# A change to a kernel

A Trainium2 kernel in raw Bass. Each change is traced through the code before it is run; then its result is given, and at the end why.

## The inputs

From the reference program:

~~~python
D_MODEL = 1024
BATCH = 1
SEQ = 512
DEPTH = 2
CHUNK = 64
N_A_LAYERS = DEPTH // 2
N_B_LAYERS = DEPTH - N_A_LAYERS
MLA_HEADS = 8
Q_LORA = 384
KV_LORA = 256
NOPE_DIM = 128
ROPE_DIM = 64
V_DIM = 128
ROPE_THETA = 10000.0
Q_BLOCK = 128
B_HEADS = 16
B_HEAD_DIM = 64
LEFT_CHUNKS = 8
BAND = (LEFT_CHUNKS + 1) * CHUNK
MAX_REL = 256
REL_TABLE = MAX_REL + CHUNK
D_FF = -(-8 * D_MODEL // (3 * 256)) * 256
EPS = 1e-6
DEPTH_2 = 1
N_HEADS = 8
HEAD_DIM = 64
N_KV_GROUPS = 2
HEADS_PER_GROUP = N_HEADS // N_KV_GROUPS
ATTN_WIDTH = N_HEADS * HEAD_DIM
KV_WIDTH = N_KV_GROUPS * HEAD_DIM
CMP_BLOCK = 32
CMP_STRIDE = 16
CMP_HIDDEN = 128
SEL_BLOCK = 64
SEL_TOP = 16
WINDOW = 512
Q_CHUNK = 64
FORCE_BONUS = 1.0e4
NEG_INF = -1.0e30
CONV_CH = 512
CONV_WIDTH = 31
FFN_DIM = 2816
FFN_CONV_WIDTH = 3
NORM_EPS = 1e-6
IN_SIZES = (ATTN_WIDTH, KV_WIDTH, KV_WIDTH, KV_WIDTH, KV_WIDTH, KV_WIDTH, KV_WIDTH,
            3 * N_HEADS, 2 * CONV_CH, 2 * D_MODEL)
N_IN = sum(IN_SIZES)
def setup_inputs(seed=0):
    out = dict(first_inputs(seed))
    for name, value in second_inputs(seed + 1).items():
        if name != "x":
            out[name + "_2"] = value
    return out
def setup_inputs(seed=0):
    import zlib
    import numpy as np
    out = dict(_drawn_inputs(seed))
    spreads = {}
    factors = {'norm1_g_2': 4.783,
     'cmp_pe_k_2': 8.0,
     'cmp_pe_v_2': 7.585,
     'cmp_k_w1_2': 5.377,
     'cmp_k_w2_2': 5.47,
     'conv_dw_b_2': 8.0,
     'conv_ln_g_2': 5.845,
     'conv_ln_b_2': 22.098,
     'norm2_g_2': 2.827,
     'ffn_dw_b_2': 7.447}
    for name, (base, spread) in spreads.items():
        noise = np.random.default_rng([zlib.crc32(name.encode()), seed]).standard_normal(out[name].shape)
        drawn = base * np.exp(spread * noise) if base else spread * noise
        out[name] = __import__('jax').numpy.asarray(drawn.astype(out[name].dtype))
    for name, factor in factors.items():
        out[name] = (out[name] * factor).astype(out[name].dtype)
    return out
~~~

## The kernel

This version passes the check below. Parts that the changes do not touch are left out, as marked.

~~~python
import numpy as np
import concourse.bass as bass
from concourse import mybir
from concourse.alu_op_type import AluOpType as ALU
F32 = mybir.dt.float32
F32R = mybir.dt.float32r
I32 = mybir.dt.int32
ACT = mybir.ActivationFunctionType
AX = mybir.AxisListType
P = 128
T = 512
D = 1024
KD = D // P
FF = 2816
KF = FF // P
QL, KVL = 384, 256
HEADS_A, NOPE, ROPE = 8, 128, 64
PAIRS_B = 8
PAIRS_C = 4
QT = T // P
# ... lines 21 to 27 left out
HUGE = 3.0e38
# ... lines 29 to 31 left out
    at = 0
# ... lines 33 to 37 left out
def weight_units(w):
# ... lines 39 to 48 left out
    def plan():
# ... lines 50 to 53 left out
        for p in range(HEADS_A // 2):
            h0, h1 = 2 * p, 2 * p + 1
            q = lambda h: [("mla_uq", k, [(h * 192, h * 192 + 128)]) for k in range(3)]
            kn = lambda h: [("mla_ukv", k, [(h * 256, h * 256 + 128)]) for k in range(2)]
            v = lambda h: [("mla_ukv", k, [(h * 256 + 128, h * 256 + 256)]) for k in range(2)]
            qr = [("mla_uq", k, [(h * 192 + 128, h * 192 + 192) for h in (h0, h1)]) for k in range(3)]
# ... lines 60 to 72 left out
        c0 = 512 + 6 * 128 + 24
# ... lines 74 to 109 left out
    at, where = 0, {}
# ... lines 111 to 125 left out
        at, n = CONST_AT[name]
# ... lines 127 to 145 left out
class Signal:
    def __init__(self, nc, name, unit=1):
        self.sem, self.unit, self.value, self.after, self.known = nc.alloc_semaphore(name), unit, 0, {}, False
    def done(self, *keys):
        self.value += self.unit
        for key in keys:
            self.after[key] = self.value
        return self.sem, self.unit
    def at(self, key):
        return self.sem, self.after[key] if self.known else 1
# ... lines 156 to 158 left out
    def wait_ge(self, sem, value):
        return self
    def then_inc(self, sem, value):
        return self
# ... lines 163 to 166 left out
def build(nc, x_in, pos_in, stream, gains_in, consts_in, rel_in, w1_in, out):
    n_units = weight_units(None)[0]
    KB = 1024
# ... lines 170 to 172 left out
    HH, HL = X + 16 * KB, X + 32 * KB
    WR = X + 48 * KB
    Y = WR + 24 * KB
    R = Y + 16 * KB
# ... lines 177 to 186 left out
    oh = sb("oh", [P, KD, T], R, F32R)
    ol = sb("ol", [P, KD, T], R + 16 * KB, F32R)
    R2 = R + 32 * KB
    cqh = sb("cqh", [P, 5, T], R2, F32R)
    cql = sb("cql", [P, 5, T], R2 + 10 * KB, F32R)
    krope = sb("krope", [P, T], R2 + 20 * KB)
    cosT = sb("cosT", [P, T], R2 + 22 * KB)
    sinT = sb("sinT", [P, T], R2 + 24 * KB)
    probsA = [sb(f"probsA{j}", [P, 1280], R2 + 26 * KB + 5 * KB * j) for j in range(2)]
    swapA = sb("swapA", [P, T], R2 + 36 * KB)
    maskA = sb("maskA", [P, T], R2 + 38 * KB)
    qn = [[sb(f"qn{b}{e}", [P, T], HH + 2 * KB * (2 * b + e)) for e in range(2)] for b in range(2)]
    kn = [[sb(f"kn{b}{e}", [P, T], HH + 8 * KB + 2 * KB * (2 * b + e)) for e in range(2)] for b in range(2)]
    vA = [[sb(f"vA{b}{e}", [P, QT, P], HH + 16 * KB + 2 * KB * (2 * b + e)) for e in range(2)] for b in range(2)]
    qr = [sb(f"qr{b}", [P, T], HH + 24 * KB + 2 * KB * b) for b in range(2)]
    PT = sb("PT", [P, QT, T], Y)
    vtmp = sb("vtmp", [P, T], Y + 8 * KB)
# ... lines 204 to 210 left out
    PTB = [sb(f"PTB{h}", [P, 1280], Y + 5 * KB * h) for h in range(2)]
    vtmpB = sb("vtmpB", [P, T], Y + 10 * KB)
# ... lines 213 to 224 left out
    tmp = [sb(f"tmp{j}", [P, T], C + 2 * KB * j) for j in range(8)]
    rs = [sb(f"rs{j}", [P, T], C + 16 * KB + 2 * KB * ((j + 2) % 3)) for j in range(3)]
# ... lines 227 to 233 left out
    stat = sb("stat", [P, 64], C3)
# ... lines 235 to 243 left out
    bank = [nc.alloc_psum_tensor(f"bank{j}", [P, T], F32) for j in range(8)]
# ... lines 245 to 249 left out
    ident, ones = cc("ident"), cc("ones")
# ... lines 251 to 259 left out
    proj, summed = Signal(nc, "projected"), Signal(nc, "summed")
    scored, turned, mixed = Signal(nc, "scored"), Signal(nc, "transposed"), Signal(nc, "mixed")
    high, squared, expd = Signal(nc, "high_part"), Signal(nc, "squared"), Signal(nc, "exponent")
    spread, made = Signal(nc, "transposed_copied"), Signal(nc, "function_applied")
    evicted, low, stats = Signal(nc, "evicted"), Signal(nc, "low_part"), Signal(nc, "statistic")
    normed, joined, formed = Signal(nc, "normalised"), Signal(nc, "joined"), Signal(nc, "vector_formed")
# ... lines 266 to 273 left out
    def round_unit(e):
        u = turn["act"]
        turn["act"] += 1
        if u >= n_units:
            return
        e.wait_ge(*raw_in[u % 2].at(u))
        if u >= 2:
            e.wait_ge(*proj.at(("unit", u - 2)))
        e.activation(whi[u % 2][:, :], raw[u % 2][:, :], ACT.Copy).then_inc(*w_hi.done(u))
# ... lines 283 to 287 left out
    def next_unit(e):
        u = turn["pe"]
        turn["pe"] += 1
        e.wait_ge(*w_lo.at(u))
        return u
    def product(e, u, blk, o, h, l, first, last):
        wh, wl = (w[u % 2][:, blk * P:(blk + 1) * P] for w in (whi, wlo))
        e.matmul(o, wh, h, start=first, stop=False)
        e.matmul(o, wh, l, start=False, stop=False)
        return e.matmul(o, wl, h, start=False, stop=last)
    def project(e, bk, hb, lb, key, ks=KD):
# ... lines 299 to 301 left out
        mm.then_inc(*proj.done(key, ("unit", u)))
    SPOT = {0: (0, 0), 2: (0, 128), 1: (1, 0), 3: (2, 0)}
    ORDER = (0, 2, 1, 3)
    PO = {0: 0, 1: 128, 2: 384, 3: 768}
    GROUPS = ((0, (0, 2)), (1, (1,)), (2, (3,)))
    def W(t):
        return (t + 1) * P
    def pe_scores(e, g, n, pieces):
        b, tiles = GROUPS[g]
        for t in tiles:
            for i, (qf, kf) in enumerate(pieces):
                mm = e.matmul(bank[b][:, SPOT[t][1]:SPOT[t][1] + W(t)], qf[:, t * P:(t + 1) * P], kf[:, 0:W(t)],
                              start=i == 0, stop=i == len(pieces) - 1)
        mm.then_inc(*scored.done((n, g)))
    def dve_min(e, n, t, pb, st, bias, scale):
        b, c = SPOT[t]
        e.tensor_tensor_reduce(out=pb[:, PO[t]:PO[t] + W(t)], in0=bank[b][:, c:c + W(t)], in1=bias[:, T - W(t):T],
                               scale=-scale, scalar=HUGE, op0=ALU.add, op1=ALU.min,
                               accum_out=stat[:, st + t:st + t + 1]).then_inc(*stats.done((n, "min", t)))
    def dve_mins(e, n, pb, st, bias, scale):
        e.wait_ge(*scored.at((n, 0)))
        dve_min(e, n, 0, pb, st, bias, scale)
        dve_min(e, n, 2, pb, st, bias, scale)
        e.wait_ge(*scored.at((n, 1)))
        dve_min(e, n, 1, pb, st, bias, scale)
        e.wait_ge(*scored.at((n, 2)))
        dve_min(e, n, 3, pb, st, bias, scale)
    def act_exp(e, n, pb, st):
        for t in ORDER:
            r = pb[:, PO[t]:PO[t] + W(t)]
            e.wait_ge(*stats.at((n, "min", t)))
            e.activation(r, r, ACT.Exp, scale=-1.0, bias=stat[:, st + t:st + t + 1],
                         accum_out=stat[:, st + 4 + t:st + 5 + t]).then_inc(*expd.done((n, t)))
    def dve_normalise(e, n, pb, st, gate=None):
        r = stat[:, st + 8:st + 12]
        e.wait_ge(*expd.at((n, ORDER[-1])))
        e.reciprocal(r, stat[:, st + 4:st + 8]).then_inc(*stats.done((n, "inv")))
        e.wait_ge(*stats.at((n, "inv")))
        if gate is not None:
            e.tensor_tensor(r, r, gate, ALU.mult).then_inc(*stats.done((n, "gated")))
            e.wait_ge(*stats.at((n, "gated")))
        for t in ORDER:
            v = pb[:, PO[t]:PO[t] + W(t)]
            e.tensor_scalar(v, v, stat[:, st + 8 + t:st + 9 + t], None, ALU.mult).then_inc(*normed.done((n, t)))
# ... lines 346 to 349 left out
    def pe_transposes(e, n, tiles, pb, banks=(5, 6)):
        for t in tiles:
            b = turn_bank("turn_pe", banks)
            e.wait_ge(*normed.at((n, t)))
            if ("copied", b) in turn:
                e.wait_ge(*spread.at(turn["copied", b]))
            for k in range(t + 1):
                mm = e.transpose(bank[b][:, k * P:(k + 1) * P], pb[:, PO[t] + k * P:PO[t] + (k + 1) * P], ident)
            mm.then_inc(*turned.done((n, t)))
            turn["copied", b] = (n, t)
    def act_spread(e, n, tiles, banks=(5, 6)):
        for t in tiles:
            b = turn_bank("turn_act", banks)
            e.wait_ge(*turned.at((n, t)))
            e.activation(PT[:, 0:t + 1, t * P:(t + 1) * P], bank[b][:, 0:W(t)].rearrange("p (k c) -> p k c", c=P),
                         ACT.Copy).then_inc(*spread.done((n, t)))
    def pe_times_v(e, n, vf, r0, r1, first=True, last=True):
        e.wait_ge(*spread.at((n, ORDER[-1])))
        for k in range(QT):
            mm = e.matmul(bank[7][r0:r1, k * P:T], vf(k), PT[:, k, k * P:T], start=first and k == 0,
                          stop=last and k == QT - 1, skip_group_check=not (first and last))
        mm.then_inc(*mixed.done(n))
    def pe_token_major(e, n, src, banks=(5, 6)):
        b = turn_bank("turn_pe", banks)
        e.wait_ge(*evicted.at(n))
        if ("copied", b) in turn:
            e.wait_ge(*spread.at(turn["copied", b]))
        for t in range(QT):
            mm = e.transpose(bank[b][:, t * P:(t + 1) * P], src[:, t * P:(t + 1) * P], ident)
        mm.then_inc(*turned.done(n))
        turn["copied", b] = n
    def act_token_major(e, n, dst, banks=(5, 6)):
        b = turn_bank("turn_act", banks)
        e.wait_ge(*turned.at(n))
        e.activation(dst[:, :, :], bank[b][:, :].rearrange("p (k c) -> p k c", c=P), ACT.Copy).then_inc(*spread.done(n))
    def dve_scale(e, bk, r, dst, key):
        e.tensor_tensor(dst, bank[bk][:, :], r[:, :], ALU.mult).then_inc(*evicted.done(key))
    def act_square(e, dst, src, key):
        e.activation(dst[:, :], src, ACT.Square).then_inc(*squared.done(key))
    def pe_sum(e, bk, src, first, last, key):
        e.matmul(bank[bk][:, :], ones, src, start=first, stop=last).then_inc(*summed.done(key))
    def dve_mean(e, r, bk, n, key):
        e.wait_ge(*summed.at(key))
        e.tensor_scalar(r[:, :], bank[bk][:, :], 1.0 / n, EPS, ALU.mult, ALU.add).then_inc(*stats.done((key, "mean")))
    def act_root(e, r, key):
        e.wait_ge(*stats.at((key, "mean")))
        e.activation(r[:, :], r[:, :], ACT.Sqrt).then_inc(*made.done((key, "root")))
    def dve_inverse(e, r, key):
        e.wait_ge(*made.at((key, "root")))
        e.reciprocal(r[:, :], r[:, :]).then_inc(*stats.done((key, "inv")))
    def dve_low(e, lo, src, gain, hi, key):
        e.wait_ge(*high.at(key))
        e.scalar_tensor_tensor(lo, src, gain, hi.bitcast(F32), ALU.mult, ALU.subtract).then_inc(*low.done(key))
# ... lines 403 to 409 left out
    def dve_table(e, n):
# ... lines 411 to 415 left out
        elif n == 1:
            op = e.tensor_scalar(ang[:, :], ang[:, :], cc("inv"), None, ALU.mult)
        elif n in (2, 9):
            op = e.tensor_scalar(kk_[:, :], ang[:, :], float(1.0 / TWO_PI), 0.0 if n == 2 else 0.25, ALU.mult, ALU.add)
        elif n in (3, 10):
            op = e.tensor_scalar(kk_[:, :], kk_[:, :], MAGIC, None, ALU.add)
        elif n in (4, 11):
            op = e.tensor_scalar(kk_[:, :], kk_[:, :], -MAGIC, None, ALU.add)
        elif n in (5, 12):
            op = e.scalar_tensor_tensor(rr[:, :], kk_[:, :], -c1, ang[:, :], ALU.mult, ALU.add)
        elif n in (6, 13):
            op = e.scalar_tensor_tensor(rr[:, :], kk_[:, :], -c2, rr[:, :], ALU.mult, ALU.add)
        elif n in (7, 14):
            op = e.scalar_tensor_tensor(rr[:, :], kk_[:, :], -c3, rr[:, :], ALU.mult, ALU.add)
        elif n == 8:
            op = e.tensor_scalar(rr[:, :], rr[:, :], PI32, -PI32, ALU.min, ALU.max)
        elif n == 15:
            e.tensor_scalar(rr[:, :], rr[:, :], float(np.pi / 2), None, ALU.add).then_inc(*formed.done("quarter"))
            e.wait_ge(*formed.at("quarter"))
            op = e.tensor_scalar(rr[:, :], rr[:, :], PI32, -PI32, ALU.min, ALU.max)
        elif n == 16:
            op = e.tensor_scalar(sinT[:, :], sinT[:, :], cc("sgn"), None, ALU.mult)
        op.then_inc(*formed.done(("table", n)))
    def latents_pe(e):
        u = next_unit(e)
        for k in range(KD):
            e.wait_ge(*low.at(("pre0", k)))
            mm = product(e, u, k, bank[0][:, :], hh[:, k, :], hl[:, k, :], k == 0, k == KD - 1)
            if k == KD - 1:
                mm.then_inc(*proj.done(("a", 0), ("unit", u)))
            e.wait_ge(*squared.at(("x", k)))
            pe_sum(e, 7, tmp[k % 2][:, :], k == 0, k == KD - 1, ("x", k))
        for m in range(1, 5):
# ... lines 449 to 452 left out
            if m == 4:
                e.wait_ge(*stats.at((("x", 7), "mean")))
# ... lines 455 to 459 left out
    def latents_act(e):
# ... lines 461 to 463 left out
        e.dma_start(maskA[:, :], consts_in[:, n_fixed:n_fixed + T]).then_inc(*mask_got.done(0))
        e.dma_start(rel[:, 255:575], rel_in).then_inc(*rel_got.done(0))
        round_unit(e)
        e.wait_ge(*gains_got.at(0))
        e.wait_ge(*consts_got.at(0))
        for k in range(KD):
            if k == 4:
                round_unit(e)
            if k % 4 == 0:
                e.wait_ge(*x_got[k // 4].at(0))
            e.activation(hh[:, k, :], x[:, k, :], ACT.Copy, scale=gg("pre0", k)).then_inc(*high.done(("pre0", k)))
# ... lines 475 to 481 left out
        round_unit(e)
        for m in range(5):
            if m:
                round_unit(e)
# ... lines 486 to 489 left out
            e.activation(cqh[:, m, :], tmp[2 + m % 4][:, :], ACT.Copy, scale=g).then_inc(*high.done(("a", m)))
# ... lines 491 to 495 left out
            if m == 0:
                e.wait_ge(*formed.at(("table", 15)))
                e.activation(cosT[:, :], rr[:, :], ACT.Sin).then_inc(*made.done("cos"))
        e.wait_ge(*formed.at("rel_ends"))
        e.dma_start(rel_dram, rel[:, :]).then_inc(*rel_put.done(0))
        round_unit(e)
    def latents_dve(e):
        e.wait_ge(*gains_got.at(0))
        e.wait_ge(*consts_got.at(0))
        tables = iter(range(17))
        for k in range(KD):
            dve_low(e, hl[:, k, :], x[:, k, :], gg("pre0", k), hh[:, k, :], ("pre0", k))
            if k < 7:
                dve_table(e, next(tables))
                dve_table(e, next(tables))
        dve_mean(e, rs[0], 7, D, ("x", 7))
        dve_table(e, next(tables))
        dve_inverse(e, rs[0], ("x", 7))
        e.wait_ge(*stats.at((("x", 7), "inv")))
        for m in range(5):
            if m == 3:
                dve_mean(e, rs[1], 6, QL, ("a", 2))
                dve_inverse(e, rs[1], ("a", 2))
            e.wait_ge(*proj.at(("a", m)))
            if m == 4:
                e.wait_ge(*squared.at(("a", 0)))
            dve_scale(e, m % 3, rs[0], tmp[2 + m % 4][:, :], ("a", m))
            dve_low(e, cql[:, m, :], tmp[2 + m % 4][:, :], gg("gq", m) if m < 3 else gg("gkv", m - 3), cqh[:, m, :], ("a", m))
            if m < 2:
                dve_table(e, next(tables))
        e.wait_ge(*rel_got.at(0))
        e.tensor_scalar(rel[:, 255:575], rel[:, 255:575], float(CHUNK) ** 0.5, None, ALU.mult).then_inc(*formed.done("rel"))
        e.wait_ge(*formed.at("rel"))
        e.tensor_copy(rel[:, 0:255], rel[:, 255:256].to_broadcast([16, 255])).then_inc(*formed.done("rel_far"))
        e.tensor_copy(rel[:, 575:640], rel[:, 574:575].to_broadcast([16, 65])).then_inc(*formed.done("rel_ends"))
    SCALE_A = float(NOPE + ROPE) ** -0.5
    NA = HEADS_A // 2
    def rope_act(e, key, src):
        for a in range(4):
            b = a ^ 1
            e.activation(swapA[32 * a:32 * a + 32, :], src[32 * b:32 * b + 32, :], ACT.Copy).then_inc(*made.done((key, "swap", a)))
    def rope_dve(e, key, src, dst):
        e.wait_ge(*made.at((key, "swap", 3)))
        e.tensor_tensor(swapA[:, :], swapA[:, :], sinT[:, :], ALU.mult).then_inc(*formed.done((key, "sin")))
# ... lines 540 to 729 stand in the diff
    def add_square(e, key, m):
        e.wait_ge(*squared.at((key, m)))
        if m > 1:
            e.wait_ge(*formed.at((key, "sq", m - 1)))
        e.tensor_tensor(tmp[7][:, :], tmp[7][:, :], tmp[m % 2][:, :], ALU.add).then_inc(*formed.done((key, "sq", m)))
    def square_tile(e, key, m, src):
        if m >= 3:
            e.wait_ge(*formed.at((key, "sq", m - 2)))
        act_square(e, tmp[m % 2] if m else tmp[7], src, (key, m))
    def token_root_pe(e, key):
        fill_clock(e, 2)
        e.wait_ge(*formed.at((key, "sq", KD - 2)))
        for t in range(QT):
            e.matmul(bank[7][:, t:t + 1], tmp[7][:, t * P:(t + 1) * P], ones[:, 0:1], start=t == 0, stop=False,
                     skip_group_check=True)
        e.wait_ge(*squared.at((key, KD - 1)))
        for t in range(QT):
            mm = e.matmul(bank[7][:, t:t + 1], tmp[(KD - 1) % 2][:, t * P:(t + 1) * P], ones[:, 0:1], start=False,
                          stop=t == QT - 1, skip_group_check=True)
        mm.then_inc(*summed.done((key, "tokens")))
        fill_clock(e, 2)
        e.wait_ge(*formed.at((key, "diagonal")))
        e.matmul(bank[7][:, :], ones, tmp[7][:, :], start=True, stop=True).then_inc(*summed.done((key, "inverse")))
        fill_clock(e, 2)
    def token_root_act(e, key, src):
        e.activation(stat[:, 28:29], cc("eps"), ACT.Sqrt).then_inc(*made.done((key, "table")))
        square_tile(e, key, KD - 1, src)
        e.wait_ge(*summed.at((key, "tokens")))
        e.activation(stat[:, 12:16], bank[7][:, 0:QT], ACT.Sqrt, scale=1.0 / D, bias=cc("eps"))\
            .then_inc(*made.done((key, "root")))
    def token_root_dve(e, key):
        e.wait_ge(*made.at((key, "root")))
        e.reciprocal(stat[:, 12:16], stat[:, 12:16]).then_inc(*stats.done((key, "tokens")))
        e.wait_ge(*stats.at((key, "tokens")))
        e.tensor_tensor(tmp[7][:, :].rearrange("p (t c) -> p t c", t=QT), ident.unsqueeze(1).to_broadcast([P, QT, P]),
                        stat[:, 12:16].unsqueeze(2).to_broadcast([P, QT, P]), ALU.mult).then_inc(*formed.done((key, "diagonal")))
    def out_pe(e, key):
        e.wait_ge(*low.at(("A", NA - 1, 1) if key == "oA" else ("B", PAIRS_B - 1)))
        for m in range(KD):
            if m >= 2:
                e.wait_ge(*evicted.at((key, m - 2)))
            project(e, m % 2, oh, ol, (key, m))
        token_root_pe(e, key)
    def out_act(e, key):
        for m in range(KD):
            round_unit(e)
# ... lines 776 to 786 left out
    def join_pe(e, key, bk, out_key):
        u = next_unit(e)
        for k in range(KD):
            e.wait_ge(*low.at((key, k)))
            mm = product(e, u, k, bank[bk][:, :], hh[:, k, :], hl[:, k, :], k == 0, k == KD - 1)
            if k == KD - 1:
                mm.then_inc(*proj.done(out_key, ("unit", u)))
            e.wait_ge(*squared.at((key, k)))
            pe_sum(e, 6, tmp[k % 2][:, :], k == 0, k == KD - 1, (key, k))
    def join_act(e, key, gain):
        for k in range(KD):
            e.wait_ge(*joined.at((key, k)))
            e.activation(hh[:, k, :], x[:, k, :], ACT.Copy, scale=gg(gain, k)).then_inc(*high.done((key, k)))
# ... lines 800 to 803 left out
    def join_tile(e, key, post, k):
# ... lines 805 to 807 left out
        e.scalar_tensor_tensor(x[:, k, :], tmp[tb][:, :], gg(post, k), x[:, k, :], ALU.mult, ALU.add)\
            .then_inc(*joined.done((key, k)))
    def join_dve(e, key, before, post, gain):
# ... lines 811 to 818 left out
        e.wait_ge(*stats.at(((key, KD - 1), "inv")))
    def ffn_pe(e, key, conv):
# ... lines 821 to 829 left out
        for half in range(2):
            for kk in range(KF // 2):
                u = next_unit(e)
                if (half, kk) == (0, 0):
                    e.wait_ge(*low.at((key, KF - 2)))
                if (half, kk) == (0, KF // 2 - 1):
                    e.wait_ge(*low.at((key, KF - 1)))
                end = kk == KF // 2 - 1
                for r, m in ([(r, m) for m in range(4) for r in range(2)] if end
# ... lines 839 to 841 left out
                    mm = product(e, u, 4 * r + m, bank[4 * half + m][:, :], fh[:, 2 * kk + r, :], fl[:, 2 * kk + r, :],
                                 kk == 0 and r == 0, end and r == 1)
                    if end and r == 1:
                        mm.then_inc(*(proj.done((key, "down", 4 * half + m), ("unit", u)) if m == 3
                                      else proj.done((key, "down", 4 * half + m))))
                if not end:
                    mm.then_inc(*proj.done(("unit", u)))
        e.wait_ge(*evicted.at((key, "down", 5)))
        token_root_pe(e, (key, "down"))
    def ffn_act(e, key, conv):
        for j in range(KF):
            round_unit(e)
            if conv:
                for r, part in enumerate(("gate", "up")):
                    if r:
                        round_unit(e)
                    e.wait_ge(*evicted.at((key, part, j)))
                    if j:
                        e.wait_ge(*(low.at((key, j - 1)) if r else formed.at((key, "product", j - 1))))
                    e.activation(tmp[4 + r][:, :], tmp[2 + r][:, :], ACT.Identity, scale=gg("fdw", (r * KF + j) * 3 + 2),
                                 bias=gg("fdwb", r * KF + j)).then_inc(*made.done((key, part, j)))
                e.wait_ge(*formed.at((key, "gate", j)))
            else:
                round_unit(e)
# ... lines 866 to 868 left out
        for half in range(2):
            for kk in range(KF // 2):
                round_unit(e)
# ... lines 872 to 878 left out
    def ffn_dve(e, key, conv):
        for j in range(KF):
            b0 = 2 if j == 0 else 0
            for r, part in enumerate(("gate", "up")):
                e.wait_ge(*proj.at((key, part, j)))
                if j and not conv:
                    e.wait_ge(*(low.at((key, j - 1)) if r else formed.at((key, "product", j - 1))))
                if j and conv:
                    e.wait_ge(*formed.at((key, part, j - 1)))
                dve_scale(e, b0 + r, rs[0], tmp[2 + r][:, :], (key, part, j))
                if conv:
                    u, acc = tmp[2 + r], tmp[4 + r]
                    e.wait_ge(*made.at((key, part, j)))
                    e.scalar_tensor_tensor(acc[:, 1:T], u[:, 0:T - 1], gg("fdw", (r * KF + j) * 3 + 1), acc[:, 1:T],
                                           ALU.mult, ALU.add).then_inc(*formed.done((key, part, j, 1)))
                    e.wait_ge(*formed.at((key, part, j, 1)))
                    e.scalar_tensor_tensor(acc[:, 2:T], u[:, 0:T - 2], gg("fdw", (r * KF + j) * 3), acc[:, 2:T],
                                           ALU.mult, ALU.add).then_inc(*formed.done((key, part, j)))
# ... lines 897 to 902 left out
            e.tensor_tensor(u[:, :], u[:, :], g[:, :], ALU.mult).then_inc(*formed.done((key, "product", j)))
            e.wait_ge(*formed.at((key, "product", j)))
            e.tensor_scalar(fh[:, j, :], u[:, :], 1.0, None, ALU.mult).then_inc(*formed.done((key, "high", j)))
            e.wait_ge(*formed.at((key, "high", j)))
            e.tensor_tensor(fl[:, j, :], u[:, :], fh[:, j, :].bitcast(F32), ALU.subtract).then_inc(*low.done((key, j)))
        for half in range(2):
            for m in range(4):
                mi = 4 * half + m
                e.wait_ge(*proj.at((key, "down", mi)))
                if conv:
                    e.tensor_tensor(x[:, mi, :], bank[mi][:, :], x[:, mi, :], ALU.add).then_inc(*evicted.done((key, "down", mi)))
# ... lines 914 to 920 left out
    PAIR_SPOT = {(0, 0): (0, 0), (0, 2): (0, P), (0, 1): (4, 0), (0, 3): (1, 0),
                 (1, 0): (2, 0), (1, 2): (2, P), (1, 1): (6, 0), (1, 3): (3, 0)}
    TURNED = (((0, 0),), ((1, 0), (3, 384)), ((2, 0),))
    TURNED_IN = ((0, 1, 4), (2, 3, 7))
    PT_AT = {0: 0, 1: 512, 3: 896, 2: 1024}
    def pair_scores_pe(e, n, qf, kf):
        for t in ORDER:
            for h in range(2):
                bk, c = PAIR_SPOT[h, t]
                r = slice(64 * h, 64 * h + 64)
                e.matmul(bank[bk][:, c:c + W(t)], qf[r, t * P:(t + 1) * P], kf[r, 0:W(t)], start=True, stop=True)\
                    .then_inc(*scored.done((n, h, bk)))
    def pair_mins_dve(e, n, h, pb, bias, scale):
        st = 16 * h
        for t in ORDER:
            bk, c = PAIR_SPOT[h, t]
            e.wait_ge(*scored.at((n, h, bk)))
            e.tensor_tensor_reduce(out=pb[:, PO[t]:PO[t] + W(t)], in0=bank[bk][:, c:c + W(t)], in1=bias[:, T - W(t):T],
                                   scale=-scale, scalar=HUGE, op0=ALU.add, op1=ALU.min,
                                   accum_out=stat[:, st + t:st + t + 1]).then_inc(*stats.done(((n, h), "min", t)))
    def pair_transposes_pe(e, n, probs):
        e.wait_ge(*stats.at(((n, 1), "min", ORDER[-1])))
        for h in range(2):
            for i, parts in enumerate(TURNED):
                for k, c in parts:
                    bk = TURNED_IN[h][i]
                    for t in range(k, QT):
                        e.wait_ge(*normed.at(((n, h), t)))
                        mm = e.transpose(bank[bk][:, c + (t - k) * P:c + (t - k + 1) * P],
                                         probs[h][:, PO[t] + k * P:PO[t] + (k + 1) * P], ident)
                mm.then_inc(*turned.done((n, h, i)))
    def pair_spread_act(e, n, PTs):
        for h in range(2):
            for i, (at, w) in enumerate(((0, 512), (512, 512), (1024, 256))):
                e.wait_ge(*turned.at((n, h, i)))
                e.activation(PTs[h][:, at:at + w], bank[TURNED_IN[h][i]][:, 0:w], ACT.Copy).then_inc(*spread.done((n, h, i)))
    def pair_times_v_pe(e, n, vf, PTs, first=True, last=True):
        e.wait_ge(*spread.at((n, 1, 2)))
# ... lines 959 to 962 left out
        mm.then_inc(*mixed.done(n))
    SCALE_B = 64.0 ** -0.5
    def load_bias(e, p, h):
        if p:
            e.wait_ge(*stats.at(((("B", p - 1), h), "min", 3)))
# ... lines 968 to 970 left out
    def b_values_pe(e, p):
# ... lines 972 to 974 left out
        mm.then_inc(*turned.done(("vB", p)))
    def b_values_act(e, p):
        e.wait_ge(*turned.at(("vB", p)))
        e.activation(vB[p % 2][:, :, :], bank[5][:, :].rearrange("p (k c) -> p k c", c=P), ACT.Copy).then_inc(*spread.done(("vB", p)))
    def b_mins_dve(e, p, h):
        e.wait_ge(*bias_got[h].at(p))
        corner = biasB[h][0:CHUNK, T - CHUNK:T]
        e.tensor_scalar(corner, corner, 0.0, MASKED, ALU.mult, ALU.add).then_inc(*formed.done(("B", p, h, "mask")))
        e.wait_ge(*formed.at(("B", p, h, "mask")))
        if p:
            e.wait_ge(*turned.at((("B", p - 1), h, 2)))
# ... lines 986 to 1016 left out
    def b_pe(e):
        b_first_pe(e)
        for p in range(PAIRS_B):
            more = p + 1 < PAIRS_B
# ... lines 1021 to 1036 left out
    def b_act(e):
        b_first_act(e)
        for p in range(PAIRS_B):
            more = p + 1 < PAIRS_B
# ... lines 1041 to 1055 left out
    def b_dve(e):
        b_first_dve(e)
        for p in range(PAIRS_B):
            more, nb = p + 1 < PAIRS_B, (p + 1) % 2
# ... lines 1060 to 1253 left out
            e.tensor_tensor(zc[:, c, :], zc[:, c, :], rs[2][:, :], ALU.mult).then_inc(*formed.done(("unit", c)))
# ... lines 1255 to 1378 left out
    def c_pe(e):
        c_first_pe(e)
        u = None
        for n in range(-2, NC_):
            p, h, br = n // 4, n // 2 % 2, n % 2
            pb = probsC[n % 3]
# ... lines 1385 to 1659 left out
~~~

## The check

Each version is built for the chip and then run in the instruction-level simulator with its race detector on. The run must end, and the outputs must be finite and agree with the reference within bounds. A version can fail by a data race, a semaphore race, a deadlock, NaN or inf, wrong values, a read of memory that it has not written, or a refusal by the build. The simulator fills memory that was never written with NaN and refuses most reads of bytes that still belong to an earlier tile.

## Change 1, to the kernel above

~~~diff
--- before.py
+++ after.py
@@ -540,190 +540,215 @@
         e.tensor_tensor(src[:, :], src[:, :], cosT[:, :], ALU.mult).then_inc(*formed.done((key, "cos")))
         e.wait_ge(*formed.at((key, "cos")))
         e.tensor_tensor(dst[:, :], src[:, :], swapA[:, :], ALU.add).then_inc(*formed.done(key))
-    def mla_unit_pe(e, which, p):
-        u = next_unit(e)
-        if which < 2:
-            if (which, p) == (0, 0):
-                e.wait_ge(*low.at(("a", 4)))
-            elif which == 0:
-                e.wait_ge(*evicted.at(("v1", p - 1)))
-            else:
-                e.wait_ge(*evicted.at(("q0", p)))
-            for k in range(3):
-                mm = product(e, u, k, bank[3][:, :], cqh[:, k, :], cql[:, k, :], k == 0, k == 2)
-            mm.then_inc(*proj.done(("q0", p) if which == 0 else ("qr", p)))
-            if which:
-                e.wait_ge(*evicted.at(("q1", p)))
-            c0, n = (0, 3) if which == 0 else (3, 2)
-            for k in range(n):
-                mm = product(e, u, 3 + k, bank[4][:, :], cqh[:, c0 + k, :], cql[:, c0 + k, :], k == 0, k == n - 1)
-            mm.then_inc(*proj.done(("q1", p) if which == 0 else ("k0", p), ("unit", u)))
-            return
+    UNIT_A = (("q0", 0, 3, 0), ("q1", 0, 3, 1)), (("qr", 0, 3, 0), ("k0", 3, 2, 1)), (("k1", 3, 2, 0), ("v0", 3, 2, 1), ("v1", 3, 2, 0))
+    BEFORE_A = {"q0": "v1", "q1": "v0", "qr": "q0", "k0": "q1", "k1": "qr", "v0": "k0", "v1": "k1"}
+    def mla_output_pe(e, u, at, p, which, i):
+        name, c0, n, j = UNIT_A[which][i]
+        if (name, p) == ("q0", 0):
+            e.wait_ge(*low.at(("a", 4)))
+        if BEFORE_A[name] in ("v0", "v1"):
+            if p:
+                e.wait_ge(*spread.at((BEFORE_A[name], p - 1)))
+        else:
+            e.wait_ge(*evicted.at((BEFORE_A[name], p)))
+        for k in range(n):
+            mm = product(e, u, at + k, bank[5 + j][:, :], cqh[:, c0 + k, :], cql[:, c0 + k, :], k == 0, k == n - 1)
+        mm.then_inc(*(proj.done((name, p), ("unit", u)) if i == len(UNIT_A[which]) - 1 else proj.done((name, p))))
+        return at + n
+    def mla_unit_pe(e, which, p, outputs=(0, 1, 2), u=None, at=0):
+        u = next_unit(e) if u is None else u
+        for i in outputs:
+            if i < len(UNIT_A[which]):
+                at = mla_output_pe(e, u, at, p, which, i)
+        return u, at
+    def mla_values_pe(e, p, i):
+        src = (vtmpB, tmp[7])[i]
+        e.wait_ge(*evicted.at((f"v{i}", p)))
+        for t in range(QT):
+            mm = e.transpose(bank[6 - i][:, t * P:(t + 1) * P], src[:, t * P:(t + 1) * P], ident)
+        mm.then_inc(*turned.done((f"v{i}", p)))
+    def mla_values_act(e, p):
+        if p >= 2:
+            e.wait_ge(*mixed.at(("A", p - 2, 1)))
+        for i in range(2):
+            e.wait_ge(*turned.at((f"v{i}", p)))
+            e.activation(vA[p % 2][i][:, :, :], bank[6 - i][:, :].rearrange("p (k c) -> p k c", c=P), ACT.Copy)\
+                .then_inc(*spread.done((f"v{i}", p)))
+    def mla_rope_act(e, p):
         e.wait_ge(*evicted.at(("qr", p)))
-        for k in range(2):
-            mm = product(e, u, k, bank[3][:, :], cqh[:, 3 + k, :], cql[:, 3 + k, :], k == 0, k == 1)
-        mm.then_inc(*proj.done(("k1", p)))
-        e.wait_ge(*evicted.at(("k0", p)))
-        for k in range(2):
-            mm = product(e, u, 2 + k, bank[4][:, :], cqh[:, 3 + k, :], cql[:, 3 + k, :], k == 0, k == 1)
-        mm.then_inc(*proj.done(("v0", p)))
-        e.wait_ge(*evicted.at(("k1", p)))
-        for k in range(2):
-            mm = product(e, u, 4 + k, bank[3][:, :], cqh[:, 3 + k, :], cql[:, 3 + k, :], k == 0, k == 1)
-        mm.then_inc(*proj.done(("v1", p), ("unit", u)))
-        pe_token_major(e, ("v0", p), vtmp)
-        pe_token_major(e, ("v1", p), tmp[7])
-    def mla_unit_act(e, which, p):
+        e.wait_ge(*formed.at(("rope", p - 1) if p else "rope_k"))
+        rope_act(e, ("rope", p), tmp[6])
+    MLA_TO = {"q0": lambda b: qn[b][0], "q1": lambda b: qn[b][1], "qr": lambda b: tmp[6], "k0": lambda b: kn[b][0],
+              "k1": lambda b: kn[b][1], "v0": lambda b: vtmpB, "v1": lambda b: tmp[7]}
+    def mla_evict_dve(e, p, name):
+        e.wait_ge(*proj.at((name, p)))
+        if name == "q0" and p >= 2:
+            e.wait_ge(*scored.at((("A", p - 2), 1, 3)))
+        if name in ("v0", "v1") and p:
+            e.wait_ge(*turned.at((name, p - 1)))
+        j = [o[3] for unit in UNIT_A for o in unit if o[0] == name][0]
+        dve_scale(e, 5 + j, rs[1] if name[0] == "q" else rs[2], MLA_TO[name](p % 2)[:, :], (name, p))
+    SPOT_A = {(0, 0): (0, 0), (0, 2): (0, P), (0, 1): (4, 0), (0, 3): (1, 0),
+              (1, 0): (2, 0), (1, 2): (2, P), (1, 1): (4, 256), (1, 3): (3, 0)}
+    def mla_scores_pe(e, p):
         b = p % 2
-        round_unit(e)
-        if which == 1:
-            e.wait_ge(*evicted.at(("qr", p)))
-            e.wait_ge(*formed.at(("rope", p - 1) if p else "rope_k"))
-            rope_act(e, ("rope", p), tmp[6])
-        elif which == 2:
-            if p >= 2:
-                e.wait_ge(*mixed.at(("A", p - 2, 1)))
-            act_token_major(e, ("v0", p), vA[b][0])
-            act_token_major(e, ("v1", p), vA[b][1])
-    def mla_unit_dve(e, which, p):
-        b = p % 2
-        if which == 0:
-            e.wait_ge(*proj.at(("q0", p)))
-            if p >= 2:
-                e.wait_ge(*mixed.at(("A", p - 2, 1)))
-            dve_scale(e, 3, rs[1], qn[b][0][:, :], ("q0", p))
-            e.wait_ge(*proj.at(("q1", p)))
-            dve_scale(e, 4, rs[1], qn[b][1][:, :], ("q1", p))
-        elif which == 1:
-            e.wait_ge(*proj.at(("qr", p)))
-            dve_scale(e, 3, rs[1], tmp[6][:, :], ("qr", p))
-            e.wait_ge(*proj.at(("k0", p)))
-            dve_scale(e, 4, rs[2], kn[b][0][:, :], ("k0", p))
-            rope_dve(e, ("rope", p), tmp[6], qr[b])
-        else:
-            e.wait_ge(*proj.at(("k1", p)))
-            dve_scale(e, 3, rs[2], kn[b][1][:, :], ("k1", p))
-            e.wait_ge(*proj.at(("v0", p)))
-            if p:
-                e.wait_ge(*turned.at(("v0", p - 1)))
-            dve_scale(e, 4, rs[2], vtmp[:, :], ("v0", p))
-            e.wait_ge(*proj.at(("v1", p)))
-            if p:
-                e.wait_ge(*turned.at(("v1", p - 1)))
-            dve_scale(e, 3, rs[2], tmp[7][:, :], ("v1", p))
-    def mla_scores_pe(e, g, p, h):
-        b, rows = p % 2, slice(64 * h, 64 * h + 64)
-        if g == 0 and h:
-            e.wait_ge(*evicted.at(("k1", p)))
-        elif g == 0:
-            e.wait_ge(*formed.at(("rope", p)))
-        if h or p:
-            e.wait_ge(*stats.at((("A", p, 0) if h else ("A", p - 1, 1), "min", (2, 1, 3)[g])))
-        pe_scores(e, g, ("A", p, h), [(qn[b][h], kn[b][h]), (qr[b][rows, :], krope[rows, :])])
-    def mla_probs_dve(e, p, h):
+        e.wait_ge(*formed.at(("rope", p)))
+        for part, rotary in enumerate((((0, 0), (1, 0), (0, 2), (1, 2)), ((0, 1), (1, 3), (0, 3), (1, 1)))):
+            opened = set()
+            if part and p:
+                e.wait_ge(*low.at(("A", p - 1, 1)))
+            for h, t in rotary:
+                bk, c = SPOT_A[h, t]
+                rows = slice(64 * h, 64 * h + 64)
+                e.matmul(bank[bk][:, c:c + W(t)], qr[b][rows, t * P:(t + 1) * P], krope[rows, 0:W(t)],
+                         start=bk not in opened, stop=False, skip_group_check=True)
+                opened.add(bk)
+            for h, t in sorted(rotary, key=lambda ht: (ht[1] == 3, ht)):
+                bk, c = SPOT_A[h, t]
+                e.matmul(bank[bk][:, c:c + W(t)], qn[b][h][:, t * P:(t + 1) * P], kn[b][h][:, 0:W(t)],
+                         start=False, stop=True, skip_group_check=True).then_inc(*scored.done((("A", p), h, t)))
+    def mla_mins_dve(e, p):
         if p:
-            e.wait_ge(*turned.at((("A", p - 1, h), ORDER[-1])))
+            e.wait_ge(*turned.at((("A", p - 1), 1, 2)))
         else:
             e.wait_ge(*mask_got.at(0))
-        dve_mins(e, ("A", p, h), probsA[h], 16 * h, maskA, SCALE_A)
-    def mla_probs_act(e, p, h):
-        if p:
-            e.wait_ge(*stats.at((("A", p - 1, h), "inv")))
-        act_exp(e, ("A", p, h), probsA[h], 16 * h)
+        for h, t in ((0, 0), (0, 2), (1, 0), (1, 2), (0, 1), (0, 3), (1, 1), (1, 3)):
+            bk, c = SPOT_A[h, t]
+            st, pb = 16 * h, probsA[h]
+            e.wait_ge(*scored.at((("A", p), h, 2 if t % 2 == 0 else t if t == 3 else None) if t != 1 else (("A", p), 1, 1)))
+            e.tensor_tensor_reduce(out=pb[:, PO[t]:PO[t] + W(t)], in0=bank[bk][:, c:c + W(t)], in1=maskA[:, T - W(t):T],
+                                   scale=-SCALE_A, scalar=HUGE, op0=ALU.add, op1=ALU.min,
+                                   accum_out=stat[:, st + t:st + t + 1]).then_inc(*stats.done(((("A", p), h), "min", t)))
+    def mla_exp_act(e, p):
+        for h in range(2):
+            if p:
+                e.wait_ge(*stats.at(((("A", p - 1), h), "inv")))
+        for h, t in ((0, 0), (0, 2), (1, 0), (1, 2), (0, 1), (0, 3), (1, 1), (1, 3)):
+            st, r = 16 * h, probsA[h][:, PO[t]:PO[t] + W(t)]
+            e.wait_ge(*stats.at(((("A", p), h), "min", t)))
+            e.activation(r, r, ACT.Exp, scale=-1.0, bias=stat[:, st + t:st + t + 1],
+                         accum_out=stat[:, st + 4 + t:st + 5 + t]).then_inc(*expd.done(((("A", p), h), t)))
+    def mla_transposes_pe(e, p, h):
+        if h == 0:
+            e.wait_ge(*stats.at(((("A", p), 1), "min", 3)))
+        for i, parts in enumerate(TURNED):
+            if (h, i) == (1, 2):
+                e.wait_ge(*spread.at((("A", p), 0, 2)))
+            for k, c in parts:
+                bk = (2 * h, 2 * h + 1, 4)[i]
+                for t in range(k, QT):
+                    e.wait_ge(*normed.at(((("A", p), h), t)))
+                    mm = e.transpose(bank[bk][:, c + (t - k) * P:c + (t - k + 1) * P],
+                                     probsA[h][:, PO[t] + k * P:PO[t] + (k + 1) * P], ident)
+            mm.then_inc(*turned.done((("A", p), h, i)))
+    def mla_spread_act(e, p, h):
+        for i, (at, w) in enumerate(((0, 512), (512, 512), (1024, 256))):
+            e.wait_ge(*turned.at((("A", p), h, i)))
+            e.activation(PTB[h][:, at:at + w], bank[(2 * h, 2 * h + 1, 4)[i]][:, 0:w], ACT.Copy)\
+                .then_inc(*spread.done((("A", p), h, i)))
+    MIXED_IN = (7, 1)
+    def mla_times_v_pe(e, p, h):
+        e.wait_ge(*spread.at((("A", p), h, 2)))
+        if p == 0:
+            e.wait_ge(*spread.at(("v1", 0)))
+            e.wait_ge(*stats.at((("a", 4), "mean")))
+        for k in range(QT):
+            mm = e.matmul(bank[MIXED_IN[h]][:, k * P:T], vA[p % 2][h][:, k, :], PTB[h][:, PT_AT[k]:PT_AT[k] + T - k * P],
+                          start=k == 0, stop=k == QT - 1)
+        mm.then_inc(*mixed.done(("A", p, h)))
     def mla_out_act(e, p, h):
         e.wait_ge(*mixed.at(("A", p, h)))
-        e.activation(oh[:, 2 * p + h, :], bank[7][:, :], ACT.Copy).then_inc(*high.done(("A", p, h)))
+        e.activation(oh[:, 2 * p + h, :], bank[MIXED_IN[h]][:, :], ACT.Copy).then_inc(*high.done(("A", p, h)))
     def mla_out_dve(e, p, h):
         e.wait_ge(*high.at(("A", p, h)))
-        e.tensor_tensor(ol[:, 2 * p + h, :], bank[7][:, :], oh[:, 2 * p + h, :].bitcast(F32), ALU.subtract)\
+        e.tensor_tensor(ol[:, 2 * p + h, :], bank[MIXED_IN[h]][:, :], oh[:, 2 * p + h, :].bitcast(F32), ALU.subtract)\
             .then_inc(*low.done(("A", p, h)))
     def mla_pe(e):
-        mla_unit_pe(e, 0, 0)
-        mla_unit_pe(e, 1, 0)
-        mla_unit_pe(e, 2, 0)
-        for g in range(3):
-            mla_scores_pe(e, g, 0, 0)
+        for which in range(3):
+            mla_unit_pe(e, which, 0)
+        mla_values_pe(e, 0, 0)
+        mla_values_pe(e, 0, 1)
         for p in range(NA):
-            b, more = p % 2, p + 1 < NA
+            more = p + 1 < NA
+            mla_scores_pe(e, p)
             if more:
                 mla_unit_pe(e, 0, p + 1)
-            pe_transposes(e, ("A", p, 0), ORDER[:2], probsA[0])
-            mla_scores_pe(e, 0, p, 1)
-            pe_transposes(e, ("A", p, 0), ORDER[2:], probsA[0])
-            mla_scores_pe(e, 1, p, 1)
-            mla_scores_pe(e, 2, p, 1)
+                mla_unit_pe(e, 1, p + 1)
+            mla_transposes_pe(e, p, 0)
             if more:
-                mla_unit_pe(e, 1, p + 1)
-            e.wait_ge(*spread.at(("v0", p)))
-            if p:
-                e.wait_ge(*low.at(("A", p - 1, 1)))
-            else:
-                e.wait_ge(*stats.at((("a", 4), "mean")))
-            pe_times_v(e, ("A", p, 0), lambda k: vA[b][0][:, k, :], 0, P)
-            pe_transposes(e, ("A", p, 1), ORDER[:2], probsA[1])
+                u, at = mla_unit_pe(e, 2, p + 1, (0,))
+            mla_transposes_pe(e, p, 1)
             if more:
-                mla_unit_pe(e, 2, p + 1)
-            pe_transposes(e, ("A", p, 1), ORDER[2:], probsA[1])
+                mla_unit_pe(e, 2, p + 1, (1, 2), u, at)
+            mla_times_v_pe(e, p, 0)
             if more:
-                for g in range(3):
-                    mla_scores_pe(e, g, p + 1, 0)
-            e.wait_ge(*low.at(("A", p, 0)))
-            pe_times_v(e, ("A", p, 1), lambda k: vA[b][1][:, k, :], 0, P)
+                mla_values_pe(e, p + 1, 0)
+                mla_values_pe(e, p + 1, 1)
+            mla_times_v_pe(e, p, 1)
     def mla_act(e):
         e.wait_ge(*evicted.at("kr"))
         rope_act(e, "rope_k", tmp[6])
-        mla_unit_act(e, 0, 0)
+        round_unit(e)
         act_root(e, rs[2], ("a", 4))
-        mla_unit_act(e, 1, 0)
-        mla_unit_act(e, 2, 0)
-        mla_probs_act(e, 0, 0)
+        round_unit(e)
+        mla_rope_act(e, 0)
+        round_unit(e)
+        mla_values_act(e, 0)
         e.wait_ge(*rel_put.at(0))
         shifted = bass.AP(tensor=rel_dram.tensor, offset=P - 1, ap=[[640, 16], [-1, P], [1, T]])
         e.dma_start(bias_dram, shifted).then_inc(*bias_put.done(0))
         for p in range(NA):
             more = p + 1 < NA
+            mla_exp_act(e, p)
+            if p:
+                mla_out_act(e, p - 1, 1)
             if more:
-                mla_unit_act(e, 0, p + 1)
-            if p:
-                e.wait_ge(*mixed.at(("A", p - 1, 1)))
-            act_spread(e, ("A", p, 0), ORDER)
-            mla_probs_act(e, p, 1)
+                round_unit(e)
             if more:
-                mla_unit_act(e, 1, p + 1)
-            e.wait_ge(*mixed.at(("A", p, 0)))
-            act_spread(e, ("A", p, 1), ORDER[:2])
+                mla_rope_act(e, p + 1)
+                round_unit(e)
+            mla_spread_act(e, p, 0)
+            mla_spread_act(e, p, 1)
+            if more:
+                round_unit(e)
             mla_out_act(e, p, 0)
             if more:
-                mla_unit_act(e, 2, p + 1)
-            act_spread(e, ("A", p, 1), ORDER[2:])
-            if more:
-                mla_probs_act(e, p + 1, 0)
-            mla_out_act(e, p, 1)
+                mla_values_act(e, p + 1)
+        mla_out_act(e, NA - 1, 1)
     def mla_dve(e):
         e.wait_ge(*proj.at("kr"))
         dve_scale(e, 0, rs[0], tmp[6][:, :], "kr")
         rope_dve(e, "rope_k", tmp[6], krope)
-        mla_unit_dve(e, 0, 0)
+        mla_evict_dve(e, 0, "q0")
+        mla_evict_dve(e, 0, "q1")
         dve_mean(e, rs[2], 7, KVL, ("a", 4))
         dve_inverse(e, rs[2], ("a", 4))
         e.wait_ge(*stats.at((("a", 4), "inv")))
-        mla_unit_dve(e, 1, 0)
-        mla_unit_dve(e, 2, 0)
-        mla_probs_dve(e, 0, 0)
+        mla_evict_dve(e, 0, "qr")
+        mla_evict_dve(e, 0, "k0")
+        rope_dve(e, ("rope", 0), tmp[6], qr[0])
+        for name in ("k1", "v0", "v1"):
+            mla_evict_dve(e, 0, name)
         for p in range(NA):
             more = p + 1 < NA
-            dve_normalise(e, ("A", p, 0), probsA[0], 0)
+            mla_mins_dve(e, p)
+            if p:
+                mla_out_dve(e, p - 1, 1)
             if more:
-                mla_unit_dve(e, 0, p + 1)
-            mla_probs_dve(e, p, 1)
-            dve_normalise(e, ("A", p, 1), probsA[1], 16)
+                mla_evict_dve(e, p + 1, "q0")
+            dve_normalise(e, (("A", p), 0), probsA[0], 0)
             if more:
-                mla_unit_dve(e, 1, p + 1)
+                mla_evict_dve(e, p + 1, "q1")
+            dve_normalise(e, (("A", p), 1), probsA[1], 16)
+            if more:
+                mla_evict_dve(e, p + 1, "qr")
+                mla_evict_dve(e, p + 1, "k0")
+                mla_evict_dve(e, p + 1, "k1")
+                rope_dve(e, ("rope", p + 1), tmp[6], qr[(p + 1) % 2])
+                mla_evict_dve(e, p + 1, "v0")
+                mla_evict_dve(e, p + 1, "v1")
             mla_out_dve(e, p, 0)
-            if more:
-                mla_unit_dve(e, 2, p + 1)
-                mla_probs_dve(e, p + 1, 0)
-            mla_out_dve(e, p, 1)
+        mla_out_dve(e, NA - 1, 1)
     def fill_clock(e, n):
         for _ in range(n):
             e.matmul(bank[5][:, :], ones, cst[:, 0:T], start=True, stop=True)
~~~

### Trace

1. The hunk, in order.
- `UNIT_A`/`BEFORE_A`: seven projections move from banks 3/4 to banks 5/6.
- `mla_values_pe/act`: value transposes through banks 6 and 5, from `vtmpB` and `tmp[7]`.
- `mla_evict_dve`: evictions by name.
- `SPOT_A`, `mla_scores_pe`: both heads scored in banks 0 to 4, in two parts.
- `mla_mins_dve`, `mla_exp_act`: eight tiles each, using `scored`, `stats` and `expd`.
- `mla_transposes_pe`, `mla_spread_act`: banks 0/1/4 and 2/3/4, into `PTB`.
- `mla_times_v_pe`, `mla_out_*`: bank 7 for head 0, bank 1 for head 1.
- `mla_pe/act/dve`: new orders.

2. Weight blocks. Unit 0 uses blocks 0-2 and 3-5. Unit 1 uses 0-2 and 3-4. Unit 2 uses 0-1, 2-3 and 4-5, the same positions as the removed code. The split call `mla_unit_pe(e, 2, p + 1, (0,))` returns `at` = 2, and the second call continues at 2 and then 4. The `("unit", u)` increment comes on the last output of each unit, so each unit is released once. The indices agree.

3. Are banks 5 and 6 free at each reuse? Bank 5 holds q0, qr, k1, v1, then the v1 transposes. Bank 6 holds q1, k0, v0, then the v0 transposes. `BEFORE_A` gives qr after q0, k0 after q1, k1 after qr, v0 after k0 and v1 after k1, each through `evicted`. The next pair's q0 and q1 wait for `spread` of v1 and v0. At p = 0 bank 6 was read by `dve_mean(e, rs[1], 6, QL, ("a", 2))`, which precedes `low` of `("a", 4)` on the Vector queue, and q0 waits for that. These reuses are ordered.

4. Accumulation flags. Part 0 has (0,0) with start in bank 0 and (0,2) without, and likewise bank 2 for head 1. Part 1 starts bank 4 at (0,1), and (1,1) goes to columns 256-511 without start. The Trainium skill's PSUM page says that `first_mm` clears the bits of the whole bank and that a later matmul overwrites where they are clear. The noPE matmuls then add. The sums are right.

5. Do two row tiles meet in bank 4? (0,1) uses rows 0-63 and (1,1) rows 64-127. Between them stand (1,3), on the same rows as (1,1), and (0,3), on the same rows as (0,1), each 512 columns wide. (1,1) has to follow the 512-column (1,3) in its own rows, while (0,1) has only 256 columns. The order in `rotary` keeps the two apart.

6. Score keys. The condition in `mla_mins_dve` gives (h, 2) for t = 0 and 2, (h, 3) for t = 3, and (1, 1) for t = 1. All these keys are signalled by `.then_inc(*scored.done((("A", p), h, t)))`. The `None` branch is never selected.

7. Trip p = 0. Scoring waits for `formed` of `("rope", 0)`. The k1 eviction comes after that rope, but the value transposes, earlier on the PE queue, waited for `evicted` of v0 and v1, which follow k1. Vector takes all eight minima, because part 1 has no extra wait when p = 0. ACT exponentiates, then rounds a unit. PE's qr for the next pair needs q0's eviction, and k0 needs q1's, which stands behind head 0's normalisation. ACT's `mla_rope_act(e, 1)` needs qr's eviction, behind head 1's normalisation; neither chain needs a later ACT item. PE's `(h, i) == (1, 2)` waits for head 0's spread, which ACT reaches once rope and rounding are done. Values, `PTB` products and bank 1's output are reachable. PE issues `mla_times_v_pe(e, 0, 1)` and goes on.

8. Buffers on that trip. `PTB[0]` and `PTB[1]` span Y to Y + 10 KiB, and `vtmpB` begins at Y + 10 KiB. `PTB` needs 1280 columns: 512 + 512 + 256. No overlap appears.

9. Trip p = 1, PE. Part 0 of `mla_scores_pe(e, 1)` fills banks 0 and 2 and signals (0,0), (0,2), (1,0), (1,2). Before part 1 comes:
`if part and p: e.wait_ge(*low.at(("A", p - 1, 1)))`
It protects bank 1, which holds the head 1 output of pair 0. Who increments `low` for `("A", 0, 1)`? Only `mla_out_dve(e, 0, 1)`.

10. Trip p = 1, Vector. The queue has `mla_mins_dve(e, p)` first and `if p: mla_out_dve(e, p - 1, 1)` after it. Inside the minima the first four tiles pass on part 0. The fifth, (0,1), waits for `scored` of `(("A", 1), 1, 1)`, which belongs to part 1. PE cannot issue part 1 until `low` of `("A", 0, 1)`, and Vector cannot reach that increment until part 1 is done. Could an earlier increment meet PE's wait? `Signal.at` returns the exact count after `("A", 0, 1)`, and all printed `low` increments are on the Vector queue, in order, so the count is one short.

11. Does ACT offer a way out? It runs `mla_exp_act(e, p)` before `mla_out_act(e, p - 1, 1)`. The exponent of (0,1) waits for the missing minimum. So `high` of `("A", 0, 1)` is never given either, which closes a second cycle through ACT. The Trainium skill's PSUM page calls ScalarE and VectorE queues strict FIFO, so neither later instruction can pass the blocked wait.

12. Weighing. Steps 2 to 8 show no fault on the way to the second pair. The cycle of steps 9 to 11 does not depend on timing and is met at p = 1 on every schedule. The forecast is a deadlock: PE waiting on `low`, Vector on `scored`, ACT on `stats`.

Verdict before the run: it deadlocks (chance of passing: 3 in 100).

### Result

The version failed with a data race.

~~~text
PsumBankConflict: PSUM bank conflict (core 0): PE WRITE(bank4) and the earlier PE WRITE(bank4) both use PSUM bank 4, partitions 0-31, and nothing orders them: the earlier instruction is PE instruction #225 and engine PE is only synchronized with PE instructions through #208. PSUM collision: two Tensor Engine matmuls from different row tiles (stationary operands at SBUF partitions 0 and 64, tiling mode 64x128) write the same PSUM bank quadrant (partitions 0-127 and 0-127) without ordering. The PE array runs different row tiles of one tiling mode concurrently; on trn2 this is NRT error 1004 (PSUM_COLLISION) at 4 or more fp32 columns per matmul and silently wrong sums at 1-2 columns.
Prior Instruction I-1651 :  PE Matmult out=[dt.float32@bank4_set:[[512, 128], [1, 256]]] in=[dt.float32@krope_65_set:[[512, 64], [1, 256]], dt.float32@qr0_84_set+128:[[512, 64], [1, 128]]] start_tensor_calc=True stop_tensor_calc=False tile_size=(64, 128) tile_position=(0, 0) 
Current Instruction I-1654 :  PE Matmult out=[dt.float32@bank4_set+256:[[512, 128], [1, 256]]] in=[dt.float32@krope_65_set+32768:[[512, 64], [1, 256]], dt.float32@qr0_84_set+32896:[[512, 64], [1, 128]]] start_tensor_calc=False stop_tensor_calc=False tile_size=(64, 128) tile_position=(64, 0) 
~~~

## Trying a fix

The message names two rotary matmuls of `mla_scores_pe`: I-1651, tile (0,1), rows 0-63, bank 4 columns 0-255, and I-1654, tile (1,1), rows 64-127, columns 256-511. The earlier is PE #225; PE is synchronised only through #208. Step 5 took (1,3) and (0,3), issued between them, for an order, but widths and queue position do not order the writes of two row tiles of one tiling mode to one bank quadrant. `SPOT_A[1, 1] = (4, 256)` set it off; banks 0 to 3 each keep one row tile. A repair must make (1,1) wait for (0,1)'s completion: banks 0 to 3 have no 256 free columns, and 5 to 7 carry projections and mixing. Steps 9 to 11 also hold: pair 1 deadlocks behind this fault, so pair p-1's head 1 output must precede `mla_mins_dve` and `mla_exp_act`.

~~~diff
--- before.py
+++ after.py
@@ -601,6 +601,10 @@
                 bk, c = SPOT_A[h, t]
                 rows = slice(64 * h, 64 * h + 64)
-                e.matmul(bank[bk][:, c:c + W(t)], qr[b][rows, t * P:(t + 1) * P], krope[rows, 0:W(t)],
-                         start=bk not in opened, stop=False, skip_group_check=True)
+                if (h, t) == (1, 1):
+                    e.wait_ge(*scored.at(("A", p, "rotary")))
+                mm = e.matmul(bank[bk][:, c:c + W(t)], qr[b][rows, t * P:(t + 1) * P], krope[rows, 0:W(t)],
+                              start=bk not in opened, stop=False, skip_group_check=True)
+                if (h, t) == (0, 1):
+                    mm.then_inc(*scored.done(("A", p, "rotary")))
                 opened.add(bk)
             for h, t in sorted(rotary, key=lambda ht: (ht[1] == 3, ht)):
@@ -700,7 +704,7 @@
         for p in range(NA):
             more = p + 1 < NA
-            mla_exp_act(e, p)
             if p:
                 mla_out_act(e, p - 1, 1)
+            mla_exp_act(e, p)
             if more:
                 round_unit(e)
@@ -732,7 +736,7 @@
         for p in range(NA):
             more = p + 1 < NA
-            mla_mins_dve(e, p)
             if p:
                 mla_out_dve(e, p - 1, 1)
+            mla_mins_dve(e, p)
             if more:
                 mla_evict_dve(e, p + 1, "q0")
~~~

PE now waits on a completion count that (0,1) itself gives, so (1,1) starts after that write. The extra `scored` increment is counted by `Signal.done`, on PE's own queue. At pair 1, `mixed` of `("A", 0, 1)` is issued before scoring, so ACT and Vector can give `high` and `low` before the minima, and PE's part 1 proceeds. The remaining risk is a hidden reuse of banks or of Y in left-out lines; the printed reuses recount cleanly, so a pass is likely. Chance of passing: 84 in 100.

The patched version passed the check.

The run confirms that the wait closes the race and that the moved output lines leave no deadlock; no run tested either alone, and the patched version was not run on a chip. It cures the fault: (1,1) starts only after (0,1) has finished. It gives up any overlap of those two matmuls, and it puts all eight minima and exponents of pair p behind pair p-1's head 1 output on the Vector and ACT queues. The first four tiles need only part 0, so the try's rule that the output must precede `mla_mins_dve` and `mla_exp_act` is stricter than needed: it has to precede only the work from tile (0,1) on. The try's "A repair must make (1,1) wait" is also too strong: another place, not run, is bank 5 for (1,1), with waits around its projections.

## Why change 1 failed

The Trainium skill's PSUM page gives the rule: different row tiles of one tiling mode may not write one bank × quadrant at the same time, and software must order them. Before the change, `mla_scores_pe` waited for the other head's `"min"` in `stats` before it reused a bank.

The hazard is the chip's own: error 1004 or wrong sums. Whether these matmuls would really overlap was not run; no wait guarantees that they do not.

The trace in hindsight. Step 5 went wrong. It picked out the exact pair, then closed it with "The order in `rotary` keeps the two apart", taking the streaming time of two intervening matmuls for an order. `SPOT_A` together with the `rows` slice showed the conflict before the run.

For the same reason step 12's "Steps 2 to 8 show no fault on the way to the second pair" is false. The message reads `qr0`, used at even p, and the block at p = 1 comes before p = 2, so the race is met at p = 0.

The deadlock of steps 9 to 11 follows from the printed lines but lies behind the race; no run showed it. The patched version does not have it: `mla_out_dve(e, p - 1, 1)` runs before `mla_mins_dve(e, p)`, and `mla_out_act(e, p - 1, 1)` before `mla_exp_act(e, p)`. Step 12 ranked it first only because step 5 had dismissed the earlier fault.

To carry over. When a change lets matmuls from different row tiles of one tiling mode write one PSUM bank and quadrant, as two heads that contract over partitions 0-63 and 64-127 do here, look for an actual wait between the two row tiles' writes. Disjoint columns do not order the pair, and neither do other matmuls of that mode issued between them.
